# A change to a kernel

A Trainium2 kernel in Tile for eight cores. Each change is traced through the code before it is run; then its result is given, and at the end why.

## The inputs

From the reference program:

~~~python
D_MODEL = 2048
BATCH = 1
SEQ = 256
DEPTH = 2
N_MIXERS = 2
N_HGRN_LAYERS = (DEPTH + N_MIXERS - 1) // N_MIXERS
N_NSA_LAYERS = DEPTH // N_MIXERS
RMS_EPS = 1e-6
HGRN_HEAD_DIM = 128
HGRN_HEADS = D_MODEL // HGRN_HEAD_DIM
HGRN_WIDTH = HGRN_HEADS * HGRN_HEAD_DIM
HGRN_CHUNK = 64
NSA_HEAD_DIM = 128
NSA_HEADS = D_MODEL // NSA_HEAD_DIM
NSA_KV_GROUPS = 4
NSA_HPG = NSA_HEADS // NSA_KV_GROUPS
NSA_WIDTH = NSA_HEADS * NSA_HEAD_DIM
NSA_KV_WIDTH = NSA_KV_GROUPS * NSA_HEAD_DIM
N_BRANCH = 3
CMP_BLOCK = 32
CMP_STRIDE = 16
SEL_BLOCK = 64
N_SELECT = 16
WINDOW = 512
PHI_HIDDEN = 128
Q_BLOCK = 32
NSA_PROJ_SIZES = (NSA_WIDTH,) + (NSA_KV_WIDTH,) * 6 + (NSA_HEADS * N_BRANCH, NSA_WIDTH)
NSA_PROJ = sum(NSA_PROJ_SIZES)
NUM_BUCKETS = 32
MAX_DISTANCE = 128
NEG_INF = -1e30
FORCE_SCORE = 1e9
kernel_name = "hybrid_hgrn2_nsa_interleaved"
_first_inputs = setup_float32
_narrow_inputs = setup_float32
~~~

The reference program's inputs, by name, type and shape, before any split over the cores:

~~~text
x: bfloat16 [1, 256, 2048]
norm_gains: bfloat16 [2, 2048]
final_gain: bfloat16 [2048]
rel_bias: bfloat16 [32, 16]
hgrn_lb: bfloat16 [3, 2048]
hgrn_w_in: bfloat16 [1, 2048, 8192]
hgrn_head_gain: bfloat16 [1, 128]
hgrn_w_out: bfloat16 [1, 2048, 2048]
nsa_w_in: bfloat16 [1, 2048, 7216]
nsa_pe_k: bfloat16 [1, 32, 128]
nsa_pe_v: bfloat16 [1, 32, 128]
nsa_phi_k_w1: bfloat16 [1, 4096, 128]
nsa_phi_k_b1: bfloat16 [1, 128]
nsa_phi_k_w2: bfloat16 [1, 128, 128]
nsa_phi_v_w1: bfloat16 [1, 4096, 128]
nsa_phi_v_b1: bfloat16 [1, 128]
nsa_phi_v_w2: bfloat16 [1, 128, 128]
nsa_w_out: bfloat16 [1, 2048, 2048]
~~~

## The kernel

This version passes the check below. Parts that the changes do not touch are left out, as marked.

~~~python
import math
from contextlib import ExitStack
import ml_dtypes
import numpy as np
import concourse.bass as bass
from concourse import mybir
BF = mybir.dt.bfloat16
F32 = mybir.dt.float32
I32 = mybir.dt.int32
ALU = mybir.AluOpType
ACTF = mybir.ActivationFunctionType
AX = mybir.AxisListType
ET = mybir.EngineType
GROUPS = [list(range(8))]
ALL = ("core_a", "core_b", "hbm")
NEG = -1e30
def input_shard_spec():
    return {
        "hgrn_w_out": (None, None, ALL),
        "nsa_w_out": (None, None, ALL),
    }
def _bucket(d):
    d = np.maximum(d, 0)
    f = np.maximum(d, 1).astype(np.float32) / np.float32(16)
    large = 16 + (np.log(f).astype(np.float32) / np.float32(math.log(8.0)) * np.float32(16)).astype(np.int32)
    large = np.minimum(large, 31)
    return np.where(d < 16, d, large)
def _onehot():
    oh = np.zeros((33, 512), dtype=np.float32)
    d = 255 - np.arange(512)
    b = _bucket(d)
    for w in range(512):
        oh[b[w] if d[w] >= 0 else 32, w] = 1.0
    return oh.astype(ml_dtypes.bfloat16)
def _consts():
    p = np.arange(128)[:, None]
    f = np.arange(128)[None, :]
    c = np.concatenate([p == f, p <= f, p + f == 127], axis=1).astype(np.float32)
    return c.astype(ml_dtypes.bfloat16)
def kernel(tc, ins, outs):
    nc = tc.nc
    out = outs[0]
    V, S, G, T, SY = nc.vector, nc.scalar, nc.gpsimd, nc.tensor, nc.sync
    x_d = ins["x"][0]
    wi1 = ins["hgrn_w_in"][0]
    wo1 = ins["hgrn_w_out"][0]
    wi2 = ins["nsa_w_in"][0]
    wo2 = ins["nsa_w_out"][0]
    ohd = nc.inline_tensor(_onehot(), name="konehot")
    kcd = nc.inline_tensor(_consts(), name="kconst")
    skew = nc.dram_tensor("skew", [2, 512], BF)
    def sync_dep(a, b, why):
        tc.add_manual_dep(
            a.ins, b.ins.name, mybir.DependencyInfo(mybir.DependencyClass.Sync, mybir.DependencyReason.DATA), reason=why
        )
    with ExitStack() as es:
        cp = es.enter_context(tc.tile_pool(name="consts", bufs=1))
        wk = es.enter_context(tc.tile_pool(name="work", bufs=1))
        ps = es.enter_context(tc.psum_pool(name="ps", bufs=8))
        es.enter_context(tc.manual_schedule(engines={ET.PE, ET.DVE, ET.Activation, ET.SP}))
        def pt(dtype=F32):
            return ps.tile([128, 512 if dtype == F32 else 1024], dtype, tag="b", name="pb")
        def wt(shape, dtype, name, tag=None, bufs=None):
            if tag is None:
                return wk.tile(shape, dtype, name=name)
            return wk.tile(shape, dtype, tag=tag, bufs=bufs, name=name)
        def w8(name):
            return wt([128, 16, 256], BF, name, "w8", 7)
        kc = cp.tile([128, 384], BF, name="kc")
        ident = kc[:, 0:128]
# ... lines 71 to 73 left out
        rowsA = cp.tile([16, 128], BF, name="rowsA")
        rowsL = cp.tile([32, 128], BF, name="rowsL")
        V.memset(rowsL[:], 0.0)
        x3 = x_d.rearrange("(i p) c -> p i c", p=128)
        def load_x(c, eng=S):
            eng.dma_start(out=xr[:, :, c * 512 : (c + 1) * 512], in_=x3[:, :, c * 512 : (c + 1) * 512])
        SY.dma_start(out=kc[:, 0:128], in_=kcd[:, 0:128])
        load_x(0)
        pid = SY.partition_id()
        S.dma_start(out=rowsA[:], in_=ins["norm_gains"][0, :].rearrange("(a b) -> a b", b=128))
        load_x(1)
        S.preload_act_table_set("natural_log_exp_and_others")
        def kp(ap):
            return ap.rearrange("(k p) c -> p k c", p=128)
        def load_rows(t, src, c0, n, a, b):
            return SY.dma_start(out=t[:, a:b, :], in_=kp(src[a * 128 : b * 128, bass.ds(c0, n)]))
        def load_cols(t, src, c0, n, chunks):
            step = 16 // chunks
            res = []
            for kk in range(0, 16, step):
                res.append(
                    SY.dma_start(
                        out=t[:, kk : kk + step, :], in_=kp(src[kk * 128 : (kk + step) * 128, bass.ds(c0, n)])
                    )
                )
            return res
        w1 = {}
        for n, blk in (("f", 1), ("q", 0), ("z", 3), ("v", 2)):
            w1[n] = w8("w1" + n)
            if n == "f":
                for a, b in ((0, 4), (4, 8), (8, 11), (11, 14), (14, 16)):
                    load_rows(w1[n], wi1, pid * 256 + blk * 2048, 256, a, b)
                    if a == 0:
                        load_x(2, SY)
                    elif a == 4:
                        load_x(3, SY)
                        SY.dma_start(
                            out=rowsL[0:6, :],
                            in_=ins["hgrn_lb"][:, bass.ds(pid * 256, 256)].rearrange("j (a b) -> j a b", b=128),
                        )
                SY.dma_start(out=kc[:, 128:384], in_=kcd[:, 128:384])
            else:
                load_cols(w1[n], wi1, pid * 256 + blk * 2048, 256, 4)
        wo1t = w8("wo1t")
        for kk in (0, 8):
            SY.dma_start(out=wo1t[:, kk : kk + 8, :], in_=kp(wo1[kk * 128 : (kk + 8) * 128, :]))
        wkv = w8("wkv")
        load_rows(wkv, wi2, pid * 256 + 3072, 256, 0, 8)
        wq2 = w8("wq2")
        wc = wt([128, 16, 128], BF, "wc")
        load_rows(wc, wi2, pid * 128 + 2048, 128, 0, 9)
        ph2 = cp.tile([128, 2, 128], BF, name="ph2")
        zero = cp.tile([128, 512], BF, name="zero")
        V.memset(zero[:], 0.0)
        onesf = cp.tile([128, 128], F32, name="onesf")
        V.memset(onesf[:], 1.0)
        epst = cp.tile([128, 1], F32, name="epst")
        V.memset(epst[:], 1e-6)
        onesn = cp.tile([128, 128], BF, name="onesn")
        V.memset(onesn[:], 1.0 / 128.0)
        oneb = cp.tile([128, 1], BF, name="oneb")
        V.memset(oneb[:], 1.0)
        ones8 = cp.tile([8, 128], BF, name="ones8")
        V.memset(ones8[:], 1.0)
        vpid = V.partition_id()
        vpar = V.snap(vpid % 2)
        vq4 = V.snap(vpid // 4)
        vq2 = V.snap(vpid // 2)
        identf = cp.tile([128, 128], F32, name="identf")
        G.tensor_copy(identf[:], ident)
        mask_i = cp.tile([128, 384], I32, name="mask_i")
        G.memset(mask_i[:, 128:256], 1)
        for o in (0, 256):
            G.tensor_copy(mask_i[:, o : o + 128], tri)
        kk_t = cp.tile([128, 4, 640], BF, name="kkt")
        G.memset(kk_t[:], 0.0)
        sct = cp.tile([128, 2, 384], BF, name="sct")
        G.memset(sct[:], 0.0)
        def warm(n):
            pw = pt()
            for _ in range(n):
                T.matmul(pw[:], zero[:, 0:128], zero[:], start=True, stop=True)
        warm(6)
        chp = pt(BF)
        T.transpose(chp[:, 0:16], rowsA[:], ident[0:16, 0:16])
        g0 = cp.tile([128, 16], F32, name="g0")
        V.tensor_copy(g0[:], chp[:, 0:16])
        ssq8 = cp.tile([128, 2, 4], F32, name="ssq8")
        junk = wt([128, 512], BF, "junk")
        def squares(cs):
            for c in cs:
                for i in range(2):
                    S.activation(
                        junk[:], xr[:, i, c * 512 : (c + 1) * 512], ACTF.Square, accum_out=ssq8[:, i, c : c + 1]
                    )
        squares(range(4))
        xT = [wt([128, 4, 256], BF, f"xT{c}") for c in range(4)]
        def xsrc(k):
            return xT[k // 4][:, k % 4, :]
        def mmT(p, w, c0, src, ks, first, last):
            for k in ks:
                T.matmul(p[:, 0:256], w[:, k, c0 : c0 + 128], src(k), start=(k == first), stop=(k == last))
        def xtrans(kk):
            p = pt(BF)
            pv = p[:].rearrange("p (k t) -> p k t", k=4)
            for k in range(4):
                for i in range(2):
                    T.transpose(
                        pv[:, k, i * 128 : (i + 1) * 128], xr[:, i, (kk + k) * 128 : (kk + k + 1) * 128], ident
                    )
            return pv
        def xevac(kk, pv, between=(None,) * 4):
            for k in range(4):
                V.tensor_scalar(xT[kk // 4][:, k, :], pv[:, k, :], g0[:, kk + k : kk + k + 1], None, ALU.mult)
                if between[k] is not None:
                    between[k]()
        def rstd_from(ss, n, name):
            r = cp.tile([128, n], F32, name="rstd" + name)
            S.activation(r[:], ss, ACTF.Ln, scale=1.0 / 2048.0, bias=epst[:])
            S.activation(r[:], r[:], ACTF.Exp, scale=-0.5)
            return r
        pf = [pt(), pt()]
        def fproj(ks):
            for k in ks:
                for j in range(2):
                    mmT(pf[j], w1["f"], j * 128, xsrc, [k], 0, 15)
        chp2 = pt(BF)
        lraw = cp.tile([128, 3, 2], F32, name="lraw")
        lbm = cp.tile([128, 2], F32, name="lbm")
        lbe = cp.tile([128, 3, 2], F32, name="lbe")
        lbs = cp.tile([128, 2], F32, name="lbs")
        lb = cp.tile([128, 2], F32, name="lb")
        oml = cp.tile([128, 2], F32, name="oml")
        noml = cp.tile([128, 2], F32, name="noml")
        def lb_sub():
            V.tensor_tensor(lbe[:], lraw[:], lbm[:].unsqueeze(1).to_broadcast([128, 3, 2]), ALU.subtract)
            S.activation(lbe[:], lbe[:], ACTF.Exp)
        ssq = cp.tile([128, 2], F32, name="ssq")
        tv = [xtrans(0), xtrans(4)]
# ... lines 213 to 219 left out
        T.transpose(chp2[:, 0:32], rowsL[:], ident[0:32, 0:32])
        xevac(12, tv[3], (None, None, lambda: V.tensor_reduce(ssq[:], ssq8[:], AX.X, ALU.add), None))
        fproj(range(8, 16))
        rstd1 = rstd_from(ssq[:], 2, "1")
# ... lines 224 to 228 left out
        def qproj(kk):
            for j in range(2):
                mmT(pq[j], w1["q"], j * 128, xsrc, range(kk, kk + 4), 0, 15)
        V.tensor_copy(lraw[:], chp2[:, 0:6].rearrange("p (j h) -> p j h", j=3))
        V.tensor_tensor(lbm[:], lraw[:, 0, :], lraw[:, 1, :], ALU.max)
        V.tensor_tensor(lbm[:], lbm[:], lraw[:, 2, :], ALU.max)
        lb_sub()
        for i in range(2):
            V.tensor_scalar(dg[:, i, :], identf[:], rstd1[:, i : i + 1], None, ALU.mult)
            T.matmul(prb[:, i * 128 : (i + 1) * 128], onesf[:], dg[:, i, :], start=True, stop=True)
        qproj(0)
        rb1 = cp.tile([128, 256], F32, name="rb1")
        V.tensor_tensor(lbs[:], lbe[:, 0, :], lbe[:, 1, :], ALU.add)
        V.tensor_tensor(lbs[:], lbs[:], lbe[:, 2, :], ALU.add)
        V.reciprocal(lbs[:], lbs[:])
        fp = wt([128, 2, 256], F32, "fp")
# ... lines 245 to 248 left out
        for h in range(2):
            V.tensor_tensor(fp[:, h, :], fp[:, h, :], prb[:, 0:256], ALU.mult)
            V.tensor_scalar(fp[:, h, :], fp[:, h, :], -40.0, None, ALU.max)
            if h == 0:
                V.tensor_tensor(lb[:], lbe[:, 0, :], lbs[:], ALU.mult)
                V.tensor_scalar(oml[:], lb[:], -1.0, 1.0, ALU.mult, ALU.add)
                V.tensor_scalar(noml[:], lb[:], -1.0, None, ALU.add)
            S.activation(fp[:, h, :], fp[:, h, :], ACTF.Exp, scale=-1.0)
            S.activation(fb[:, h, :], fp[:, h, :], ACTF.Ln, bias=1.0)
            S.activation(fa[:, h, :], fp[:, h, :], ACTF.Ln, scale=lb[:, h : h + 1], bias=1.0)
        S.activation(rb1[:], prb[:, 0:256], ACTF.Copy)
        gpid = G.partition_id()
        rowsB = cp.tile([128, 128], BF, name="rowsB")
        G.memset(rowsB[:], 0.0)
        tab = cp.tile([64, 2], BF, name="tab")
        G.memset(tab[:], NEG)
        G.dma_start(out=rowsB[0:1, :], in_=ins["hgrn_head_gain"][0:1, :])
        G.dma_start(
# ... lines 267 to 269 left out
        onehot = cp.tile([33, 512], BF, name="onehot")
# ... lines 271 to 275 left out
        xs = cp.tile([128, 2, 256], BF, name="xs")
        G.tensor_copy(xs[:], xr[:, :, bass.ds(G.snap(gpid * 256), 256)])
        perm = cp.tile([128, 2, 2, 128], BF, name="perm")
        G.memset(perm[:], 0.0)
        for e in range(2):
            for hh in range(2):
                G.tensor_copy(perm[:, e, hh, 64 * hh : 64 * hh + 64], ident[:, e:128:2])
        kT = wt([128, 2, 256], BF, "kT")
        bb = wt([128, 2, 256], F32, "bb")
        b6 = bb[:].rearrange("p h (u i c) -> p h u i c", c=32, i=4)
        d1 = wt([128, 2, 256], F32, "d1")
        ee = cp.tile([128, 2, 48], F32, name="ee")
        eb = cp.tile([128, 2, 48], BF, name="eb")
# ... lines 289 to 294 left out
        def gate_a(h):
            V.tensor_tensor_scan(bb[:, h, :], fa[:, h, :], fb[:, h, :], 0.0, ALU.add, ALU.subtract)
            V.tensor_tensor(
                d1[:, h, :].rearrange("p (n c) -> p n c", c=32), bb[:, h, :].rearrange("p (n c) -> p n c", c=32),
                bb[:, h, 15:256:32].unsqueeze(2).to_broadcast([128, 8, 32]), ALU.subtract,
            )
            V.tensor_scalar(d1[:, h, :], d1[:, h, :], -80.0, 80.0, ALU.max, ALU.min)
            e4 = ee[:, h, 0:40].rearrange("p (u i j) -> p u i j", u=2, i=5)
            mids = b6[:, h, :, :, 15]
# ... lines 304 to 313 left out
        def gate_b(h):
            S.activation(fb[:, h, :], fb[:, h, :], ACTF.Exp, scale=-1.0)
            S.activation(xk[:, h, :], d1[:, h, :], ACTF.Exp, scale=-1.0)
            S.activation(eb[:, h, :], ee[:, h, :], ACTF.Exp)
            S.activation(xq[:, h, :], d1[:, h, :], ACTF.Exp)
            (V if h == 0 else G).tensor_scalar(kT[:, h, :], fb[:, h, :], noml[:, h : h + 1], oml[:, h : h + 1], ALU.mult, ALU.add)
            G.tensor_tensor(xqs[:, h, :], xq[:, h, :], rb1[:], ALU.mult)
        def gate_c(h):
            kv_ = kk_t[:, 2 * h : 2 * h + 2, :]
# ... lines 323 to 343 left out
        def gate_d(h):
            V.scalar_tensor_tensor(qd[:, h, :], pq[h][:, 0:256], 128.0 ** -0.5, xqs[:, h, :], ALU.mult, ALU.mult)
            V.tensor_tensor(
                qr[:, h, :].rearrange("p (i c) -> p i c", c=32), qd[:, h, 128:256].rearrange("p (i c) -> p i c", c=32),
                eb[:, h, 40:44].unsqueeze(2).to_broadcast([128, 4, 32]), ALU.mult,
            )
        gate_c(0)
        gate_d(0)
        on = wt([128, 256], F32, "on")
        og0 = wt([128, 256], BF, "og0")
        def scores(h):
            p = pt()
            for u in range(2):
                for i in range(4):
                    c0 = u * 256 + i * 32
                    T.matmul(
                        p[:, c0 : c0 + 32], kk_t[:, 2 * h + u, i * 128 : (i + 1) * 128],
                        qd[:, h, u * 128 + i * 32 : u * 128 + (i + 1) * 32], start=True, stop=True,
                    )
            T.matmul(p[:, 128:256], kk_t[:, 2 * h, 512:640], qr[:, h, :], start=True, stop=True)
            V.copy_predicated(sct[:, h, :], mask_i[:], p[:, 0:384])
        def values(h):
            po = pt()
            T.matmul(po[:, 0:256], vv[h][:, 0, :], sct[:, h, 0:256], start=True, stop=False)
            T.matmul(po[:, 128:256], vv[h][:, 1, :], sct[:, h, 256:384], start=False, stop=True)
            osq = wt([128, 256], BF, "osq", "osq", 2)
            S.activation(osq[:], po[:, 0:256], ACTF.Square)
            return po, osq
        rn = [wt([128, 256], F32, f"rn{h}") for h in range(2)]
        def hnorm_a(h, osq):
            pm = pt()
            T.matmul(pm[:, 0:256], onesn[:], osq[:], start=True, stop=True)
            return pm
        def rn_ln(h, pm):
            S.activation(rn[h][:], pm[:, 0:256], ACTF.Ln, bias=epst[:])
        def rn_exp(h):
            S.activation(rn[h][:], rn[h][:], ACTF.Exp, scale=-0.5)
        HALF = [slice(0, 128), slice(128, 256)]
        for kk in range(0, 16, 4):
            mmT(pz0, w1["z"], 0, xsrc, range(kk, kk + 4), 0, 15)
        z0 = wt([128, 256], F32, "z0")
        e0 = wt([128, 256], F32, "e0")
        S.activation(z0[:], pz0[:, 0:256], ACTF.Copy)
        G.tensor_tensor(z0[:], z0[:], rb1[:], ALU.mult)
        G.tensor_scalar(e0[:], z0[:], -40.0, None, ALU.max)
        chb = pt(BF)
        T.transpose(chb[:, 0:128], rowsB[:], ident)
        chv = cp.tile([128, 5], F32, name="chv")
        V.tensor_copy(chv[:], chb[:, 0:5])
        peb = cp.tile([128, 2, 32], BF, name="peb")
        V.tensor_copy(peb[:], chb[:, 32:96].rearrange("p (a l) -> p a l", a=2))
        g1 = chv[:, 1:3]
        vv = [wt([128, 2, 128], BF, f"vv{h}") for h in range(2)]
        pvv0 = [pt(), pt()]
        pvv1 = [pt(), pt()]
        pvv = [[p[:, 0:128] for p in pv2] for pv2 in (pvv0, pvv1)]
        def vproj(h, i, ks):
            for k in ks:
                T.matmul(pvv[h][i], xsrc(k)[:, HALF[i]], w1["v"][:, k, HALF[h]], start=(k == 0), stop=(k == 15))
        def vevac(h, i_s=(0, 1)):
            for i in i_s:
                S.activation(vv[h][:, i, :], pvv[h][i], ACTF.Copy, scale=rstd1[:, i : i + 1])
        for kk in (0, 4, 8):
            for i in range(2):
                vproj(0, i, range(kk, kk + 4))
        scores(0)
        for i in range(2):
            vproj(0, i, range(12, 16))
        vevac(0)
        pes = cp.tile([128, 32], BF, name="pes")
        V.tensor_copy(pes[:], peb[:, bass.ds(vq4, 1), :].squeeze(1))
        S.activation(e0[:], e0[:], ACTF.Exp, scale=-1.0)
        S.activation(e0[:], e0[:], ACTF.Ln, bias=1.0)
        gate_c(1)
        gate_d(1)
        vproj(1, 0, range(8))
        po0, osq0 = values(0)
        S.activation(e0[:], e0[:], ACTF.Exp, scale=-1.0)
        vproj(1, 0, range(8, 16))
        pm0 = hnorm_a(0, osq0)
        vevac(1, [0])
        rn_ln(0, pm0)
        rn_exp(0)
        vproj(1, 1, range(10))
        V.tensor_tensor(z0[:], z0[:], e0[:], ALU.mult)
        scores(1)
        vproj(1, 1, range(10, 16))
        vevac(1, [1])
        V.scalar_tensor_tensor(z0[:], po0[:, 0:256], chv[:, 0:1], z0[:], ALU.mult, ALU.mult)
        first_og = V.tensor_tensor(og0[:], z0[:], rn[0][:], ALU.mult)
        pz1 = [pt(), pt()]
        def zhalf(n, ks):
            for k in ks:
                T.matmul(pz1[n][:, 0:128], w1["z"][:, k, 128:256], xsrc(k)[:, HALF[n]], start=(k == 0), stop=(k == 15))
        zhalf(0, range(12))
        po1, osq1 = values(1)
        zhalf(0, range(12, 16))
        z1 = [wt([128, 128], F32, f"z1{n}") for n in range(2)]
        e1 = [wt([128, 128], F32, f"e1{n}") for n in range(2)]
        og1 = [wt([128, 128], BF, f"og1{n}") for n in range(2)]
        def zz1(n):
            V.tensor_tensor(z1[n][:], pz1[n][:, 0:128], rb1[:, HALF[n]], ALU.mult)
            V.tensor_scalar(e1[n][:], z1[n][:], -40.0, None, ALU.max)
        zz1(0)
        zhalf(1, range(4))
        pm1 = hnorm_a(1, osq1)
        rn_ln(1, pm1)
        S.activation(e1[0][:], e1[0][:], ACTF.Exp, scale=-1.0)
        rn_exp(1)
        S.activation(e1[0][:], e1[0][:], ACTF.Ln, bias=1.0)
        zhalf(1, range(4, 16))
        V.scalar_tensor_tensor(on[:], po1[:, 0:256], chv[:, 0:1], rn[1][:], ALU.mult, ALU.mult)
        zz1(1)
        S.activation(e1[0][:], e1[0][:], ACTF.Exp, scale=-1.0)
        S.activation(e1[1][:], e1[1][:], ACTF.Exp, scale=-1.0)
        S.activation(e1[1][:], e1[1][:], ACTF.Ln, bias=1.0)
        S.activation(e1[1][:], e1[1][:], ACTF.Exp, scale=-1.0)
        V.tensor_tensor(z1[0][:], z1[0][:], on[:, HALF[0]], ALU.mult)
        mid_og = V.tensor_tensor(og1[0][:], z1[0][:], e1[0][:], ALU.mult)
        V.tensor_tensor(z1[1][:], z1[1][:], on[:, HALF[1]], ALU.mult)
        last_og = V.tensor_tensor(og1[1][:], z1[1][:], e1[1][:], ALU.mult)
        pxs = pt(BF)
        for i in range(2):
            for j in range(2):
                T.transpose(
                    pxs[:, j * 256 + i * 128 : j * 256 + (i + 1) * 128], xs[:, i, j * 128 : (j + 1) * 128], ident
                )
        prr = pt()
        T.matmul(prr[0:2, :], tab[0:33, :], onehot[:], start=True, stop=True)
        ppe = pt()
        for e in range(2):
            for hh in range(2):
                T.matmul(
                    ppe[:, e * 16 : e * 16 + 16], perm[:, e, hh, :], pes[:, 16 * hh : 16 * hh + 16],
                    start=(hh == 0), stop=(hh == 1),
                )
        def ags(cc, moves):
            incs = [
                cc.remote_dma_broadcast_einops(d, c, remote_sem=cc.sems[n], repeat=pat)
                for n, (d, c, pat) in enumerate(moves)
            ]
            for n, (d, c, pat) in enumerate(moves):
                cc.wait_inc(cc.sems[n], incs[n], acquire=[d])
        GA = "R p f -> S p R f"
        oall = [wt([128, 8, 256], BF, "oall0"), wt([128, 8, 128], BF, "oall1"), wt([128, 8, 128], BF, "oall2")]
        with tc.collective(
            replica_groups=GROUPS, shared_outs=[o[:] for o in oall], sems=3, stream="o"
        ) as cc:
            ags(cc, [(oall[0][:], og0[:], GA)] + [(oall[1 + n][:], og1[n][:], GA) for n in range(2)])
        xsT = wt([128, 2, 256], F32, "xsT")
        V.tensor_copy(xsT[:], pxs[:, 0:512].rearrange("p (j t) -> p j t", j=2))
        xsg = wt([128, 2, 256], F32, "xsg")
        for j in range(2):
            V.tensor_scalar(xsg[:, j, :], xsT[:, j, :], g1[:, j : j + 1], None, ALU.mult)
        ld = load_rows(wkv, wi2, pid * 256 + 3072, 256, 8, 16)
        sync_dep(ld, first_og, "loads behind the gather")
        ld = load_rows(wc, wi2, pid * 128 + 2048, 128, 9, 16)
        sync_dep(ld, last_og, "loads behind the gather")
        warm(1)
        py = [[pt(), pt()], [pt(), pt()]]
        def proj1(j, n, h):
            for r in range(8):
                src = oall[0][:, r, HALF[n]] if h == 0 else oall[1 + n][:, r, :]
                T.matmul(
                    py[j][n][:, 0:128], wo1t[:, 2 * r + h, HALF[j]], src,
                    start=(h == 0 and r == 0), stop=(h == 1 and r == 7),
                )
        for n in range(2):
            for j in range(2):
                proj1(j, n, 0)
        x1T = wt([128, 2, 256], F32, "x1T")
        msg = [wt([128, 2, 128], BF, f"msg{n}") for n in range(2)]
        sqx = wt([128, 2, 256], BF, "sqx")
        pst = pt()
        x1r = wt([128, 2, 256], F32, "x1r")
        pxr = pt()
        for n in range(2):
            for j in range(2):
                proj1(j, n, 1)
            for j in range(2):
                last_msg = V.scalar_tensor_tensor(
                    msg[n][:, j, :], py[j][n][:, 0:128], g1[:, j : j + 1], xsg[:, j, HALF[n]], ALU.mult, ALU.add
                )
            for j in range(2):
                V.tensor_tensor(x1T[:, j, HALF[n]], py[j][n][:, 0:128], xsT[:, j, HALF[n]], ALU.add)
            S.activation(sqx[:, :, HALF[n]], x1T[:, :, HALF[n]], ACTF.Square)
        for n in range(2):
            for j in range(2):
                T.transpose(
                    pxr[:, n * 256 + j * 128 : n * 256 + (j + 1) * 128], x1T[:, j, HALF[n]], identf[:]
                )
            for j in range(2):
                T.matmul(pst[0:1, HALF[n]], oneb[:], sqx[:, j, HALF[n]], start=(j == 0), stop=(j == 1))
        cS = cp.tile([1, 2, 256], BF, name="cS")
        V.tensor_copy(cS[:, 0, :], pst[0:1, 0:256])
        last_c = V.tensor_tensor(cS[:, 1, :], pst[0:1, 0:256], cS[:, 0, :], ALU.subtract)
        rr = cp.tile([2, 512], BF, name="rr")
        V.tensor_copy(rr[:], prr[0:2, :])
        kx = wt([128, 2, 256], BF, "kx")
        V.tensor_copy(kx[:, :, 240:256], ppe[:, 0:32].rearrange("p (e l) -> p e l", e=2))
        cb1 = cp.tile([128, 1], F32, name="cb1")
        V.tensor_copy(cb1[:], chv[:, 3:5][:, bass.ds(vq4, 1)])
        gm = cp.tile([128, 1], F32, name="gm")
        V.tensor_scalar(gm[:], tri[:, 30:31], -1.0, 1.0, ALU.mult, ALU.add)
        xall = [wt([128, 8, 256], BF, f"xall{n}") for n in range(2)]
        cR = cp.tile([8, 2, 256], BF, name="cR")
        with tc.collective(
            replica_groups=GROUPS, shared_outs=[xall[0][:], xall[1][:], cR[:]], sems=3, stream="x"
        ) as cc:
            ags(cc, [(xall[n][:], msg[n][:].rearrange("p j t -> p (j t)"), GA) for n in range(2)]
                + [(cR[:].rearrange("p a f -> p (a f)"), cS[:].rearrange("p a f -> p (a f)"), "R p f -> S (R p) f")])
        phw = w8("phw")
        phi_k = []
        def load_phi(lh, n):
            cond = pid < 4 if n == "k" else pid >= 4
            src = ins[f"nsa_phi_{n}_w1"][0].rearrange("(lh ll dp e) h -> lh dp ll (e h)", lh=2, ll=16, e=2)
            ld = SY.dma_start(out=phw[lh * 64 : (lh + 1) * 64, :, :], in_=src[lh], cond=cond)
            if n == "k":
                phi_k.append(ld)
            else:
                tc.declare_no_dep(ld.ins, phi_k[lh].ins, reason="exactly one of the pair writes")
        ld = load_rows(wq2, wi2, pid * 256, 256, 0, 4)
        sync_dep(ld, last_msg, "loads behind the gather")
        ld = load_rows(wq2, wi2, pid * 256, 256, 4, 10)
        sync_dep(ld, last_c, "loads behind the gather")
        load_rows(wq2, wi2, pid * 256, 256, 10, 16)
        load_phi(0, "k")
        SY.dma_start(out=skew[:, :], in_=rr[:])
        load_phi(0, "v")
        biasF = cp.tile([128, 2, 384], BF, name="biasF")
        V.tensor_copy(x1r[:], pxr[:].rearrange("p (i c) -> p i c", i=2))
        def hsrc(k, n):
            return xall[n][:, k // 2, HALF[k % 2]]
        def mm2(p, w, c0, n):
            for k in range(16):
                T.matmul(p[:, HALF[n]], w[:, k, c0 : c0 + 128], hsrc(k, n), start=(k == 0), stop=(k == 15))
        pkv = [pt(), pt()]
        for n in range(2):
            for u in range(2):
                mm2(pkv[u], wkv, u * 128, n)
        stg = wt([128, 8, 256], BF, "stg")
        G.memset(stg[:], 0.0)
        rcv = wt([128, 8, 256], BF, "rcv")
        stg4 = stg[:].rearrange("p (a b) f -> p a b f", a=2)
        for u in range(2):
            last_stg = V.tensor_copy(
                stg4[:, bass.ds(vpar, 1), 2 * u : 2 * u + 2, :].squeeze(1),
                pkv[u][:, 0:256].unsqueeze(1).to_broadcast([128, 2, 256]),
            )
        with tc.collective(replica_groups=GROUPS, shared_outs=[rcv[:]], sems=1, stream="kv") as cc:
            inc = cc.remote_dma_broadcast_einops(
                rcv[:], stg[:], remote_sem=cc.sems[0], rearrange="R p S f -> S p R f"
            )
            cc.wait_inc(cc.sems[0], inc, acquire=[rcv[:]])
        load_phi(1, "k")
        sync_dep(phi_k[1], last_stg, "loads behind the exchange")
        for h in range(2):
            SY.dma_start(out=biasF[:, h, :], in_=bass.AP(skew, h * 512, [[1, 128], [1, 384]]))
        load_phi(1, "v")
        wg = wt([128, 16, 6], BF, "wg")
        SY.dma_start(out=wg[:], in_=kp(wi2[:, bass.ds(pid * 6 + 5120, 6)]))
        SY.dma_start(out=ph2[:, 0, :], in_=ins["nsa_phi_k_w2"][0])
        SY.dma_start(out=ph2[:, 1, :], in_=ins["nsa_phi_v_w2"][0])
        wz2 = w8("wz2")
        load_cols(wz2, wi2, pid * 256 + 5168, 256, 2)
        wo2t = w8("wo2t")
        gfin = cp.tile([128, 256], BF, name="gfin")
        pr2 = pt()
        for a in range(2):
            T.matmul(pr2[:, 0:256], ones8[:], cR[:, a, :], start=(a == 0), stop=(a == 1))
        for i in range(2):
            for a in range(2):
                T.matmul(
                    pr2[:, 256 + i : 257 + i], cR[:, a, i * 128 : (i + 1) * 128], ones8[:, 0:1],
                    start=(a == 0), stop=(a == 1),
                )
        rb2x = cp.tile([128, 258], F32, name="rb2x")
        S.activation(rb2x[:], pr2[:, 0:258], ACTF.Ln, scale=1.0 / 2048.0, bias=epst[:])
        S.activation(rb2x[:], rb2x[:], ACTF.Exp, scale=-0.5)
        S.preload_act_table_set("exp_and_others")
        rb2 = rb2x[:, 0:256]
        hrs = cp.tile([128, 2], F32, name="hrs")
        V.tensor_scalar(hrs[:], rb2x[:, 256:258], 0.5, None, ALU.mult)
        pcu = pt()
        mm2(pcu, wc, 0, 0)
        mm2(pcu, wc, 0, 1)
        cu = wt([128, 256], BF, "cu")
        V.tensor_tensor(cu[:], pcu[:, 0:256], rb2, ALU.mult)
        q2 = wt([128, 2, 256], BF, "q2")
        pq2 = [pt(), pt()]
        mm2(pq2[0], wq2, 0, 0)
        ppm = pt()
        for e in range(2):
            for hh in range(2):
                T.matmul(
                    ppm[:, e * 240 : (e + 1) * 240], perm[:, e, hh, :], cu[:, 16 * hh : 16 * hh + 240],
                    start=(hh == 0), stop=(hh == 1),
                )
        S.activation(kx[:, :, 0:240], ppm[:, 0:480].rearrange("p (e t) -> p e t", e=2), ACTF.Copy)
        mm2(pq2[0], wq2, 0, 1)
        kvl = wt([128, 4, 256], BF, "kvl")
        rcv4 = rcv[:].rearrange("p (n b) f -> p n b f", b=2)
# ... lines 646 to 649 left out
        V.scalar_tensor_tensor(q2[:, 0, :], pq2[0][:, 0:256], 128.0 ** -0.5, rb2, ALU.mult, ALU.mult)
        pa, pbk = [None, None], [None, None]
        nm = [cp.tile([128, 2, 2], F32, name=f"nm{h}") for h in range(2)]
        sm = [cp.tile([128, 2, 2], F32, name=f"sm{h}") for h in range(2)]
        cf = [cp.tile([128, 2, 2], F32, name=f"cf{h}") for h in range(2)]
        pr0 = [wt([128, 2, 128], BF, f"pra{h}") for h in range(2)]
        pr1 = [wt([128, 2, 256], BF, f"prb{h}") for h in range(2)]
        def logits(h):
            pa[h] = pt()
            pbk[h] = pt()
            for b in range(2):
                o = pbk[h][:, b * 128 : (b + 1) * 128]
                T.matmul(o, q2[:, h, 0:128], kvl[:, 2 * b, 0:128], start=True, stop=False)
                T.matmul(o, flip, biasF[:, h, 128:256], start=False, stop=True)
            for b in range(2):
                o = pa[h][:, b * 256 : (b + 1) * 256]
                T.matmul(o, q2[:, h, 128:256], kvl[:, 2 * b, :], start=True, stop=False)
                T.matmul(o, flip, biasF[:, h, 0:256], start=False, stop=True)
        def lsrc(h, i):
            return (pbk[h][:, 0:256] if i == 0 else pa[h][:]).rearrange("p (b s) -> p b s", b=2)
        def pdst(h, i):
            return pr0[h] if i == 0 else pr1[h]
        def smax_r(h, i):
            V.tensor_reduce(nm[h][:, i, :], lsrc(h, i), AX.X, ALU.max, negate=True)
        def smax_e(h, i, bs=(0, 1)):
            for b in bs:
                S.activation(
                    pdst(h, i)[:, b, :], lsrc(h, i)[:, b, :], ACTF.Exp, bias=nm[h][:, i, b : b + 1],
                    accum_out=sm[h][:, i, b : b + 1],
                )
        def norm_a(h, i_s):
            V.scalar_tensor_tensor(
                cf[h][:, i_s, :], gt[:, i_s, 3 * h + 1 : 3 * h + 3], 1.0, sm[h][:, i_s, :], ALU.add, ALU.mult
            )
        def norm_b(h, i):
            for b in range(2):
                if (h, i) == (1, 1):
                    S.activation(pdst(h, i)[:, b, :], pdst(h, i)[:, b, :], ACTF.Copy, scale=cf[h][:, i, b : b + 1])
                else:
                    (G if (h, i) == (0, 1) else V).tensor_scalar(
                        pdst(h, i)[:, b, :], pdst(h, i)[:, b, :], cf[h][:, i, b : b + 1], None, ALU.mult
                    )
        prT0 = wt([128, 4, 128], BF, "prT0")
        prT1 = wt([128, 8, 128], BF, "prT1")
        mm2(pq2[1], wq2, 128, 0)
        pvt = pt(BF)
        for b in range(2):
# ... lines 697 to 704 left out
        for ll in range(16):
            for e in range(2):
# ... lines 707 to 710 left out
                if ll == 0 and e == 0:
                    for ld in phi_k:
                        sync_dep(mm, ld, "first half of the pair")
        ph2s = cp.tile([128, 128], BF, name="ph2s")
        u = cp.tile([128, 15], F32, name="u")
        u2 = cp.tile([128, 15], F32, name="u2")
        gu = cp.tile([128, 15], BF, name="gu")
        smax_r(0, 0)
        smax_e(0, 0)
        smax_r(0, 1)
        V.tensor_tensor(cb1[:], cb1[:], pcm[:, 15:16], ALU.add)
        smax_e(0, 1, [0])
        V.tensor_scalar(ph2s[:], ph2[:, bass.ds(vq4, 1), :].squeeze(1), 0.5, None, ALU.mult)
        V.tensor_scalar(u[:], pcm[:, 0:15], cb1[:], None, ALU.add)
        S.activation(u2[:], pcm[:, 0:15], ACTF.Square, bias=cb1[:])
        V.scalar_tensor_tensor(u2[:], u2[:], 1.0 / 0.044715, u[:], ALU.add, ALU.mult)
# ... lines 727 to 730 left out
        gt = cp.tile([128, 2, 6], F32, name="gt")
        pg = pt()
        pw2 = pt()
        def gates(i):
            for k in range(16):
                T.matmul(
                    pg[:, i * 8 : i * 8 + 6], hsrc(k, i), wg[:, k, :], start=(k == 0), stop=(k == 15)
                )
# ... lines 739 to 745 left out
        cms = cp.tile([128, 16], BF, name="cms")
# ... lines 747 to 755 left out
        cma = cp.tile([128, 8, 16], BF, name="cma")
        cma4 = cma[:].rearrange("p (n g) j -> p n g j", n=2)
        cmv = cp.tile([128, 4, 32], BF, name="cmv")
        G.memset(cmv[:], 0.0)
        vcm = cp.tile([128, 4, 128], BF, name="vcm")
        G.memset(vcm[:], 0.0)
        with tc.collective(replica_groups=GROUPS, shared_outs=[cma[:]], sems=1, stream="c") as cc:
# ... lines 763 to 767 left out
        cmk = cp.tile([128, 16], BF, name="cmk")
# ... lines 769 to 773 left out
        gc = cp.tile([128, 2, 2], F32, name="gc")
# ... lines 775 to 781 left out
        zt = [wt([128, 2, 128], F32, f"zt{i}") for i in range(2)]
        def zmm(i, h, ks):
            for k in ks:
                T.matmul(
                    pz2[i][h][:, h * 128 : (h + 1) * 128], wz2[:, k, h * 128 : (h + 1) * 128], hsrc(k, i),
                    start=(k == 0), stop=(k == 15),
                )
        def zgate(i, hs):
            n = hs.stop - hs.start
            V.tensor_tensor(
                zg[i][:, hs, :], pz2[i][hs.start][:, hs.start * 128 : hs.stop * 128].rearrange("p (h t) -> p h t", h=n),
                rb2x[:, HALF[i]].unsqueeze(1).to_broadcast([128, n, 128]), ALU.mult,
            )
        def zgate2(i, hs):
            S.activation(zt[i][:, hs, :], zg[i][:, hs, :], ACTF.Tanh, scale=0.5)
        def zgate3(i, hs):
            V.scalar_tensor_tensor(zg[i][:, hs, :], zt[i][:, hs, :], 1.0, zg[i][:, hs, :], ALU.add, ALU.mult)
# ... lines 799 to 813 left out
        cmx = cp.tile([128, 4], F32, name="cmx")
        cl = cp.tile([128, 4, 15], F32, name="cl")
        csm = cp.tile([128, 2, 2], F32, name="csm")
        ccf = cp.tile([128, 2, 2], F32, name="ccf")
        pcr = cp.tile([128, 4, 32], BF, name="pcr")
# ... lines 819 to 842 left out
        pcT = cp.tile([128, 128], BF, name="pcT")
# ... lines 844 to 866 left out
        def att(i, hs):
            V.scalar_tensor_tensor(
                at[i][:, hs.start * 128 : hs.stop * 128], po[i][hs.start][:, hs.start * 128 : hs.stop * 128], 0.25,
                zg[i][:, hs, :].rearrange("p h t -> p (h t)"), ALU.mult, ALU.mult,
            )
# ... lines 872 to 896 left out
        with tc.collective(replica_groups=GROUPS, shared_outs=[a[:] for a in alls], sems=4, stream="a") as cc:
            ags(cc, [(aall[i][h][:], at[i][:, HALF[h]], GA) for i in range(2) for h in range(2)])
        PIECES = [(0, 0, 128), (0, 128, 128), (1, 0, 128), (1, 128, 64), (1, 192, 64)]
        py3 = [pt() for _ in PIECES]
        def proj2(n, h):
            i, c, w = PIECES[n]
            for r in range(8):
                T.matmul(
                    py3[n][:, 0:w], aall[i][h][:, r, :], wo2t[:, 2 * r + h, c : c + w],
                    start=(r == 0 and h == 0), stop=(r == 7 and h == 1),
                )
# ... lines 908 to 921 left out
        with tc.collective(replica_groups=GROUPS, shared_outs=falls, sems=5, stream="f") as cc:
            ags(cc, [(falls[n], msgf[n][:], GA) for n in range(5)])
        fin = wt([128, 2, 8, 256], BF, "fin", "xx", 1)
        ss3 = cp.tile([128, 3], F32, name="ss3")
        eps3 = cp.tile([128, 1], F32, name="eps3")
# ... lines 927 to 929 left out
        def store(i, r, n):
            SY.dma_start(
                out=out[0, i * 128 : (i + 1) * 128, r * 256 : (r + n) * 256],
                in_=fin[:, i, r : r + n].rearrange("p r c -> p (r c)"),
            )
        fb04 = fb0.rearrange("p (a r) f -> p r a f", a=2)
        def scale0(r, n, act=False):
            o = fin[:, 0, r : r + n].rearrange("p r (a c) -> p r a c", a=2)
            src = fb04[:, r : r + n, :, 0:128]
            if act:
                S.activation(o, src, ACTF.Copy, scale=r30[:])
            else:
                V.tensor_scalar(o, src, r30[:], None, ALU.mult)
# ... lines 943 to 952 left out
        r31 = cp.tile([128, 1], F32, name="rstdf1")
# ... lines 954 to 957 left out
        def fin1(r, n, a, act=False):
            if a == 0:
                o, src = fin[:, 1, r : r + n, 0:128], fb1[:, r : r + n, 0:128]
            else:
                o = fin[:, 1, r : r + n, 128:256].rearrange("p r (a c) -> p r a c", a=2)
                src = fb2[:, r : r + n, :, 0:64]
            if act:
                S.activation(o, src, ACTF.Copy, scale=r31[:])
            else:
                V.tensor_scalar(o, src, r31[:], None, ALU.mult)
# ... lines 968 to 977 left out
~~~

## The check

Each version is built for the chip and then run in the instruction-level simulator with its race detector on. The run must end, and the outputs must be finite and agree with the reference within bounds. A version can fail by a data race, a semaphore race, a deadlock, NaN or inf, wrong values, a read of memory that it has not written, or a refusal by the build. The simulator fills memory that was never written with NaN and refuses most reads of bytes that still belong to an earlier tile. Tile gives a tile its slot at its first write; tiles of one tag take their slots in the order in which the code first writes them, while other ready work may be reordered; a deadlock over slots is found when the kernel is built.

## Change 1, to the kernel above

~~~diff
--- before.py
+++ after.py
@@ -121,7 +121,7 @@
         load_rows(wkv, wi2, pid * 256 + 3072, 256, 0, 8)
         wq2 = w8("wq2")
         wc = wt([128, 16, 128], BF, "wc")
-        load_rows(wc, wi2, pid * 128 + 2048, 128, 0, 9)
+        load_rows(wc, wi2, pid * 128 + 2048, 128, 0, 4)
         ph2 = cp.tile([128, 2, 128], BF, name="ph2")
         zero = cp.tile([128, 512], BF, name="zero")
         V.memset(zero[:], 0.0)
@@ -421,62 +421,59 @@
         S.activation(e0[:], e0[:], ACTF.Exp, scale=-1.0)
         vproj(1, 0, range(8, 16))
         pm0 = hnorm_a(0, osq0)
+        pxs = pt(BF)
+        for i in range(2):
+            for j in range(2):
+                T.transpose(
+                    pxs[:, j * 256 + i * 128 : j * 256 + (i + 1) * 128], xs[:, i, j * 128 : (j + 1) * 128], ident
+                )
         vevac(1, [0])
         rn_ln(0, pm0)
         rn_exp(0)
         vproj(1, 1, range(10))
         V.tensor_tensor(z0[:], z0[:], e0[:], ALU.mult)
+        V.scalar_tensor_tensor(z0[:], po0[:, 0:256], chv[:, 0:1], z0[:], ALU.mult, ALU.mult)
+        first_og = V.tensor_tensor(og0[:], z0[:], rn[0][:], ALU.mult)
         scores(1)
         vproj(1, 1, range(10, 16))
         vevac(1, [1])
-        V.scalar_tensor_tensor(z0[:], po0[:, 0:256], chv[:, 0:1], z0[:], ALU.mult, ALU.mult)
-        first_og = V.tensor_tensor(og0[:], z0[:], rn[0][:], ALU.mult)
+        xsT = wt([128, 2, 256], F32, "xsT")
+        V.tensor_copy(xsT[:], pxs[:, 0:512].rearrange("p (j t) -> p j t", j=2))
         pz1 = [pt(), pt()]
         def zhalf(n, ks):
             for k in ks:
                 T.matmul(pz1[n][:, 0:128], w1["z"][:, k, 128:256], xsrc(k)[:, HALF[n]], start=(k == 0), stop=(k == 15))
-        zhalf(0, range(12))
+        zhalf(0, range(14))
         po1, osq1 = values(1)
-        zhalf(0, range(12, 16))
+        zhalf(0, range(14, 16))
         z1 = [wt([128, 128], F32, f"z1{n}") for n in range(2)]
         e1 = [wt([128, 128], F32, f"e1{n}") for n in range(2)]
+        t1 = [wt([128, 128], F32, f"t1{n}") for n in range(2)]
         og1 = [wt([128, 128], BF, f"og1{n}") for n in range(2)]
         def zz1(n):
             V.tensor_tensor(z1[n][:], pz1[n][:, 0:128], rb1[:, HALF[n]], ALU.mult)
             V.tensor_scalar(e1[n][:], z1[n][:], -40.0, None, ALU.max)
+            V.scalar_tensor_tensor(t1[n][:], po1[:, HALF[n]], chv[:, 0:1], z1[n][:], ALU.mult, ALU.mult)
         zz1(0)
-        zhalf(1, range(4))
+        xsg = wt([128, 2, 256], F32, "xsg")
+        for j in range(2):
+            V.tensor_scalar(xsg[:, j, :], xsT[:, j, :], g1[:, j : j + 1], None, ALU.mult)
+        zhalf(1, range(6))
         pm1 = hnorm_a(1, osq1)
         rn_ln(1, pm1)
         S.activation(e1[0][:], e1[0][:], ACTF.Exp, scale=-1.0)
         rn_exp(1)
         S.activation(e1[0][:], e1[0][:], ACTF.Ln, bias=1.0)
-        zhalf(1, range(4, 16))
-        V.scalar_tensor_tensor(on[:], po1[:, 0:256], chv[:, 0:1], rn[1][:], ALU.mult, ALU.mult)
+        zhalf(1, range(6, 16))
         zz1(1)
+        S.activation(e1[1][:], e1[1][:], ACTF.Exp, scale=-1.0)
         S.activation(e1[0][:], e1[0][:], ACTF.Exp, scale=-1.0)
-        S.activation(e1[1][:], e1[1][:], ACTF.Exp, scale=-1.0)
         S.activation(e1[1][:], e1[1][:], ACTF.Ln, bias=1.0)
         S.activation(e1[1][:], e1[1][:], ACTF.Exp, scale=-1.0)
-        V.tensor_tensor(z1[0][:], z1[0][:], on[:, HALF[0]], ALU.mult)
-        mid_og = V.tensor_tensor(og1[0][:], z1[0][:], e1[0][:], ALU.mult)
-        V.tensor_tensor(z1[1][:], z1[1][:], on[:, HALF[1]], ALU.mult)
-        last_og = V.tensor_tensor(og1[1][:], z1[1][:], e1[1][:], ALU.mult)
-        pxs = pt(BF)
-        for i in range(2):
-            for j in range(2):
-                T.transpose(
-                    pxs[:, j * 256 + i * 128 : j * 256 + (i + 1) * 128], xs[:, i, j * 128 : (j + 1) * 128], ident
-                )
-        prr = pt()
-        T.matmul(prr[0:2, :], tab[0:33, :], onehot[:], start=True, stop=True)
-        ppe = pt()
-        for e in range(2):
-            for hh in range(2):
-                T.matmul(
-                    ppe[:, e * 16 : e * 16 + 16], perm[:, e, hh, :], pes[:, 16 * hh : 16 * hh + 16],
-                    start=(hh == 0), stop=(hh == 1),
-                )
+        for n in range(2):
+            V.tensor_tensor(t1[n][:], t1[n][:], rn[1][:, HALF[n]], ALU.mult)
+        mid_og = V.tensor_tensor(og1[0][:], t1[0][:], e1[0][:], ALU.mult)
+        last_og = V.tensor_tensor(og1[1][:], t1[1][:], e1[1][:], ALU.mult)
         def ags(cc, moves):
             incs = [
                 cc.remote_dma_broadcast_einops(d, c, remote_sem=cc.sems[n], repeat=pat)
@@ -490,17 +487,13 @@
             replica_groups=GROUPS, shared_outs=[o[:] for o in oall], sems=3, stream="o"
         ) as cc:
             ags(cc, [(oall[0][:], og0[:], GA)] + [(oall[1 + n][:], og1[n][:], GA) for n in range(2)])
-        xsT = wt([128, 2, 256], F32, "xsT")
-        V.tensor_copy(xsT[:], pxs[:, 0:512].rearrange("p (j t) -> p j t", j=2))
-        xsg = wt([128, 2, 256], F32, "xsg")
-        for j in range(2):
-            V.tensor_scalar(xsg[:, j, :], xsT[:, j, :], g1[:, j : j + 1], None, ALU.mult)
         ld = load_rows(wkv, wi2, pid * 256 + 3072, 256, 8, 16)
         sync_dep(ld, first_og, "loads behind the gather")
-        ld = load_rows(wc, wi2, pid * 128 + 2048, 128, 9, 16)
+        load_rows(wc, wi2, pid * 128 + 2048, 128, 4, 6)
+        ld = load_rows(wc, wi2, pid * 128 + 2048, 128, 6, 12)
         sync_dep(ld, last_og, "loads behind the gather")
-        warm(1)
-        py = [[pt(), pt()], [pt(), pt()]]
+        py = [[pt() for _ in range(2)] for _ in range(2)]
+        py = [[py[n][j] for n in range(2)] for j in range(2)]
         def proj1(j, n, h):
             for r in range(8):
                 src = oall[0][:, r, HALF[n]] if h == 0 else oall[1 + n][:, r, :]
@@ -511,8 +504,17 @@
         for n in range(2):
             for j in range(2):
                 proj1(j, n, 0)
+        prr = pt()
+        T.matmul(prr[0:2, :], tab[0:33, :], onehot[:], start=True, stop=True)
+        ppe = pt()
+        for e in range(2):
+            for hh in range(2):
+                T.matmul(
+                    ppe[:, e * 16 : e * 16 + 16], perm[:, e, hh, :], pes[:, 16 * hh : 16 * hh + 16],
+                    start=(hh == 0), stop=(hh == 1),
+                )
         x1T = wt([128, 2, 256], F32, "x1T")
-        msg = [wt([128, 2, 128], BF, f"msg{n}") for n in range(2)]
+        msg = [[wt([128, 128], BF, f"msg{n}{j}") for j in range(2)] for n in range(2)]
         sqx = wt([128, 2, 256], BF, "sqx")
         pst = pt()
         x1r = wt([128, 2, 256], F32, "x1r")
@@ -522,18 +524,32 @@
                 proj1(j, n, 1)
             for j in range(2):
                 last_msg = V.scalar_tensor_tensor(
-                    msg[n][:, j, :], py[j][n][:, 0:128], g1[:, j : j + 1], xsg[:, j, HALF[n]], ALU.mult, ALU.add
+                    msg[n][j][:], py[j][n][:, 0:128], g1[:, j : j + 1], xsg[:, j, HALF[n]], ALU.mult, ALU.add
                 )
             for j in range(2):
                 V.tensor_tensor(x1T[:, j, HALF[n]], py[j][n][:, 0:128], xsT[:, j, HALF[n]], ALU.add)
             S.activation(sqx[:, :, HALF[n]], x1T[:, :, HALF[n]], ACTF.Square)
-        for n in range(2):
+        def x1stat(n):
             for j in range(2):
                 T.transpose(
                     pxr[:, n * 256 + j * 128 : n * 256 + (j + 1) * 128], x1T[:, j, HALF[n]], identf[:]
                 )
             for j in range(2):
                 T.matmul(pst[0:1, HALF[n]], oneb[:], sqx[:, j, HALF[n]], start=(j == 0), stop=(j == 1))
+        xall = [[wt([128, 8, 128], BF, f"xall{n}{j}") for j in range(2)] for n in range(2)]
+        def hsrc(k, n):
+            return xall[n][k % 2][:, k // 2, :]
+        pkv = [pt(), pt()]
+        def kvproj(n, j):
+            for u in range(2):
+                for k in range(j, 16, 2):
+                    T.matmul(
+                        pkv[u][:, HALF[n]], wkv[:, k, u * 128 : (u + 1) * 128], hsrc(k, n),
+                        start=(k == 0), stop=(k == 15),
+                    )
+        x1stat(0)
+        kvproj(0, 0)
+        x1stat(1)
         cS = cp.tile([1, 2, 256], BF, name="cS")
         V.tensor_copy(cS[:, 0, :], pst[0:1, 0:256])
         last_c = V.tensor_tensor(cS[:, 1, :], pst[0:1, 0:256], cS[:, 0, :], ALU.subtract)
@@ -545,12 +561,11 @@
         V.tensor_copy(cb1[:], chv[:, 3:5][:, bass.ds(vq4, 1)])
         gm = cp.tile([128, 1], F32, name="gm")
         V.tensor_scalar(gm[:], tri[:, 30:31], -1.0, 1.0, ALU.mult, ALU.add)
-        xall = [wt([128, 8, 256], BF, f"xall{n}") for n in range(2)]
         cR = cp.tile([8, 2, 256], BF, name="cR")
         with tc.collective(
-            replica_groups=GROUPS, shared_outs=[xall[0][:], xall[1][:], cR[:]], sems=3, stream="x"
+            replica_groups=GROUPS, shared_outs=[a[:] for b in xall for a in b] + [cR[:]], sems=5, stream="x"
         ) as cc:
-            ags(cc, [(xall[n][:], msg[n][:].rearrange("p j t -> p (j t)"), GA) for n in range(2)]
+            ags(cc, [(xall[n][j][:], msg[n][j][:], GA) for n in range(2) for j in range(2)]
                 + [(cR[:].rearrange("p a f -> p (a f)"), cS[:].rearrange("p a f -> p (a f)"), "R p f -> S (R p) f")])
         phw = w8("phw")
         phi_k = []
@@ -562,8 +577,9 @@
                 phi_k.append(ld)
             else:
                 tc.declare_no_dep(ld.ins, phi_k[lh].ins, reason="exactly one of the pair writes")
-        ld = load_rows(wq2, wi2, pid * 256, 256, 0, 4)
+        ld = load_rows(wc, wi2, pid * 128 + 2048, 128, 12, 16)
         sync_dep(ld, last_msg, "loads behind the gather")
+        load_rows(wq2, wi2, pid * 256, 256, 0, 4)
         ld = load_rows(wq2, wi2, pid * 256, 256, 4, 10)
         sync_dep(ld, last_c, "loads behind the gather")
         load_rows(wq2, wi2, pid * 256, 256, 10, 16)
@@ -572,15 +588,12 @@
         load_phi(0, "v")
         biasF = cp.tile([128, 2, 384], BF, name="biasF")
         V.tensor_copy(x1r[:], pxr[:].rearrange("p (i c) -> p i c", i=2))
-        def hsrc(k, n):
-            return xall[n][:, k // 2, HALF[k % 2]]
         def mm2(p, w, c0, n):
             for k in range(16):
                 T.matmul(p[:, HALF[n]], w[:, k, c0 : c0 + 128], hsrc(k, n), start=(k == 0), stop=(k == 15))
-        pkv = [pt(), pt()]
-        for n in range(2):
-            for u in range(2):
-                mm2(pkv[u], wkv, u * 128, n)
+        kvproj(0, 1)
+        kvproj(1, 0)
+        kvproj(1, 1)
         stg = wt([128, 8, 256], BF, "stg")
         G.memset(stg[:], 0.0)
         rcv = wt([128, 8, 256], BF, "rcv")
~~~

### Trace

1. Hunks in order.
- The first `wc` load shrinks from rows 0–9 to 0–4.
- `pxs` (tag "b") and its four transposes move up behind `hnorm_a(0, osq0)`. The `po0` product and `first_og` move ahead of `scores(1)`, and the `xsT` copy moves behind `vevac(1, [1])`.
- The `zhalf` splits change to 14/2 and 6/10. New tiles `t1[0..1]` replace `on`, `xsg` moves behind `zz1(0)`, and two `e1` Exp calls swap.
- `prr` and `ppe` move behind the four `proj1(j, n, 0)`; `warm(1)` goes; `py` is built in another order.
- The rest of the `wc` loads become 4–6, 6–12 and later 12–16.
- `msg` becomes 2×2 tiles of [128,128], and `xall` becomes 2×2 tiles of [128,8,128].
- `pst`/`pxr` work is split into `x1stat(0)` and `x1stat(1)`. `pkv` and `kvproj` are moved up, with `kvproj(0, 0)` between the two.
- Collective "x" goes to five semaphores. The `kvproj` calls for (0,1), (1,0) and (1,1) stay after it.

2. Is every row of `wc` loaded? The ranges 0–4, 4–6, 6–12 and 12–16 cover 16 with no overlap. All four are traced before `mm2(pcu, wc, 0, 0)`, so that reader has its writers.

3. Moved `pxs`: its sources are `xs`, written by `G.tensor_copy(xs[:], ...)` far above, and `ident`. The bfloat16 transposes write whole 128-column blocks, an even contiguous count from an aligned address, so the paired-word write described by the Trainium skill's PSUM page does no harm. `xsT` reads `pxs[:, 0:512]`, all four blocks at offsets 0, 128, 256 and 384.

4. Does the earlier `pxs` starve the eight PSUM slots? First writes near it run: two `pvv0`, the `scores(0)` tile, `pvv1[0]`, `po0`, `pm0`, `pxs`, `pvv1[1]`, the `scores(1)` tile. The ninth can take a slot left by `pvv0`, whose readers are in `vevac(0)`. Next come `pz1[0]`, `po1`, `pz1[1]` and `pm1`. `pm1` may need the slot of `po0`, which ends at the moved `V.scalar_tensor_tensor(z0[:], po0[:, 0:256], ...)`. That one waits only for earlier work, so no cycle arises here.

5. Vector order: `first_og` needs `rn[0]`, whose Ln and Exp need `pm0`; the Scalar queue has `vevac(1, [0])` ahead, needing `vproj(1, 0, range(8, 16))`, already issued on the Tensor queue. `scores(1)` follows, and its `copy_predicated` waits behind `first_og`. The Tensor queue meets that result only at `values(1)`. This closes.

6. New `t1`: `V.scalar_tensor_tensor(t1[n][:], po1[:, HALF[n]], chv[:, 0:1], z1[n][:], ...)` has one PSUM tensor input, the limit on the PSUM page; `z1[n]` is written two lines earlier. Both halves of `po1` come from `values(1)`, traced before `zz1(0)`. Then t1 × rn[1] × e1 is the same product as before: po1·gain·rn·z·sigmoid. `rn[1]` is written before its use, and `on` is no longer read. `og1` keeps its meaning.

7. `py`: the first comprehension makes `py[n][j]`, the second re-indexes to `py[j][n]`, so creation order now follows write order (0,0), (1,0), (0,1), (1,1). Each bank holds one group, start at h=0, r=0 and stop at h=1, r=7. The moved `prr` and `ppe` have banks of their own.

8. PSUM flags in `kvproj`: for u=0, n=0, j=0 it runs k=0,2,…,14 with `start=(k == 0)`; k=1,3,…,15 follow in `kvproj(0, 1)`, with stop at 15. Does the start of n=1 in the same bank wipe a half-made sum? `kvproj(1, 0)` comes after `kvproj(0, 1)`, so the n=0 group is complete when the bits of the 2 KiB bank are cleared, and its data stay. Tensor matmuls complete in program order by the TensorE page. Sound.

9. Who writes what `kvproj(0, 0)` reads? `hsrc(k, 0)` for even k gives `xall[0][0][:, k // 2, :]`: k=0 reads slice 0, k=8 slice 4, k=14 slice 7. Search for a write of `xall[0][0]`: the only one is `ags(cc, [(xall[n][j][:], msg[n][j][:], GA) ...` inside collective "x". In the code this stands after `kvproj(0, 0)`, `x1stat(1)`, `cS`, `last_c`, `rr`, `kx` and `cR`. Between `xall = [[wt(...)` and `kvproj(0, 0)` there is no write at all. In the old text all `mm2(pkv[u], wkv, ...)` calls followed the collective.

10. Might the read still be ordered behind the gather? Dependencies are taken from accesses in traced order. At `kvproj(0, 0)` the tile has no earlier writer, so there is no read-after-write edge. `cc.wait_inc(cc.sems[n], incs[n], acquire=[d])` is traced later and covers readers after it. No `sync_dep` names these matmuls. The Tensor engine is under `manual_schedule`, so `kvproj(0, 0)` stays ahead of `x1stat(1)`.

11. Could an edge in the other direction rescue it? The collective's later write of `xall[0][0]` can only become ordered after the read, which cements the wrong order. If the read were instead made to wait for the gather as a whole, the gather of `cR` sends `cS`, which needs `pst` from `x1stat(1)`, behind these matmuls on the Tensor queue; that would be a cycle. Also a slot is given at the first write, and here the first access is a read. Thus sixteen matmuls (eight k values, two u) take bytes nobody has written under that name: NaN fill, or bytes of an earlier tile.

12. The rest briefly. Collective "x" lists five moves and `sems=5`, with `cc.sems[n]` for n=0..4. `GA` fits [128,128] into [128,8,128]. `hsrc` indexing agrees with the msg split by j. Left-out readers such as the gate lines cannot be inspected in full; they come later and do not bear on step 9.

13. Weighing: the one fault is step 9, met on every schedule, since no printed line writes `xall[0][0]` before it is read. The forecast is a read of never-written memory at the first matmul of `kvproj(0, 0)`. A lesser possibility is that the builder turns the read before allocation into a deadlock or a refusal.

Verdict before the run: it reads memory that it has not written, or goes out of bounds (chance of passing: 4 in 100).

### Result

The version read memory that it had not written, or went out of bounds.

~~~text
concourse.bass_interp.WorkerFailure: Worker process crashed during simulation: 1 (exit code 1), 2 (exit code 1), 3 (exit code 1), 4 (exit code 1), 5 (exit code 1), 7 (exit code 1), 8 (exit code 1)
Worker 1 raised RuntimeError: Attempt to read data for sbuf tensor xall00_775 (id: 97) accessed memory that's uninitialized
(The other workers' errors are in this exception's `raised`, and on stderr.)
~~~

## Trying a fix

Step 9 found it: `xall00_775` is `xall[0][0]`, whose first access is `kvproj(0, 0)` ahead of collective "x". The seven workers listed fail; only worker 1's tensor is shown. The call must follow the gather; as step 11 notes, `cS` needs `x1stat(1)`, so the gather stays put.

~~~diff
--- before.py
+++ after.py
@@ -549,5 +549,4 @@
                     )
         x1stat(0)
-        kvproj(0, 0)
         x1stat(1)
         cS = cp.tile([1, 2, 256], BF, name="cS")
@@ -592,4 +591,5 @@
             for k in range(16):
                 T.matmul(p[:, HALF[n]], w[:, k, c0 : c0 + 128], hsrc(k, n), start=(k == 0), stop=(k == 15))
+        kvproj(0, 0)
         kvproj(0, 1)
         kvproj(1, 0)
~~~

All four `kvproj` calls now follow the collective, so each read of `xall` waits for its own count. Each `pkv` bank finishes its n=0 sum before n=1 starts. The first writes of `pkv` come two calls later, after `pst` and `pxr`, and can take `py` slots already read by then; no tile is added. The remaining risk is a second fault behind the early stop, in the left-out lines or the moved gathers and loads. Chance of passing: 86 in 100.

The patched version passed the check.

The pass confirms that reads of `xall` traced behind the gather are ordered; the patched version was not run on a chip. It cures the fault but gives up the first block's place between `x1stat(0)` and `x1stat(1)`. "so the gather stays put" is not forced: only the `cR` move needs `cS`, so the `xall` moves could get an earlier collective. "two calls later" is one on the Tensor queue, `x1stat(1)`. No hunk is proven alone.

## Why change 1 failed

The rule comes from the tools: called as it is here, `cc.wait_inc` only declares a coming count, and `acquire=[d]` makes this core's later accesses of `d` wait for it. Before the change every `mm2(pkv[u], wkv, ...)` was such a later access.

A chip would be harmed too: the code puts no wait for the peers' data before these hoisted matmuls, so they would multiply whatever bytes lie there.

The trace in hindsight. The forecast was right. Step 9 decided it, and step 11's count of sixteen matmuls (eight k, two u) holds.

Step 10's account of `wait_inc` agrees with the tools' rule. Step 13 left open a deadlock or a refusal by the build; the message settles that the version built and reached the simulator. The cycle of step 11 holds for a wait on the gather as a whole, not for one on the `xall` moves, which send `msg`.

Step 12 rested in part on left-out readers, and said so. Step 4 followed slots only as far as `pm1`; the patched version keeps that PSUM order, and no slot fault showed there.

To carry over. When matmuls that consume a gathered tile are hoisted, check that the collective's `wait_inc` with that tile in `acquire=` is still traced before the first read. If the same collective also carries data produced behind those matmuls, either split it and trace the tile's part before the matmuls, or leave the matmuls behind the whole collective.
